# A change to a kernel

A Trainium2 kernel in Tile. Each change is traced through the code before it is run; then its result is given, and at the end why.

## The inputs

From the reference program:

~~~python
D_MODEL = 1024
BATCH = 1
SEQ = 2048
DEPTH = 1
EPS = 1e-6
N_HEADS_ATT = 8
N_KV_HEADS = 2
HEAD_DIM_ATT = 64
GROUP_SIZE = N_HEADS_ATT // N_KV_HEADS
WINDOW = 128
BLOCK = 128
N_HEADS_M = 4
HEAD_DIM_M = 128
CHUNK = 128
CONV_WIDTH = 3
ATT_Q = N_HEADS_ATT * HEAD_DIM_ATT
ATT_KV = N_KV_HEADS * HEAD_DIM_ATT
M_W = N_HEADS_M * HEAD_DIM_M
MIX_WIDTH = ATT_Q + M_W
N_GATES = 4 * N_HEADS_M
IN_SIZES = [ATT_Q, ATT_KV, ATT_KV, M_W, M_W, M_W, M_W, N_GATES]
IN_COLS = int(sum(IN_SIZES))
IN_SPLITS = [int(s) for s in np.cumsum(IN_SIZES)[:-1]]
D_FF = ((8 * D_MODEL // 3 + 255) // 256) * 256
N_MOD = 6
kernel_name = "hymba_style_attn_mlstm_encoder_layer"
_drawn_inputs = setup_inputs
def setup_inputs(seed: int = 0) -> dict:
    key = jax.random.key(seed)
    ks = jax.random.split(key, 20)
    nrm = lambda k, shape, scale: jax.random.normal(k, shape, jnp.float32) * scale
    gain = lambda k, shape: 1.0 + 0.02 * jax.random.normal(k, shape, jnp.float32)
    fb = jnp.linspace(3.0, 6.0, N_HEADS_M, dtype=jnp.float32)
    b_gates = jnp.concatenate([
        nrm(ks[8], (DEPTH, N_HEADS_M), 0.1),
        fb + nrm(ks[9], (DEPTH, N_HEADS_M), 0.1),
        nrm(ks[10], (DEPTH, N_HEADS_M), 0.1),
        fb + nrm(ks[11], (DEPTH, N_HEADS_M), 0.1),
    ], axis=-1)
    return {
        "x": nrm(ks[0], (BATCH, SEQ, D_MODEL), 1.0),
        "c": nrm(ks[1], (BATCH, D_MODEL), 1.0),
        "w_mod": nrm(ks[2], (DEPTH, D_MODEL, N_MOD * D_MODEL), D_MODEL ** -0.5),
        "b_mod": nrm(ks[3], (DEPTH, N_MOD * D_MODEL), 0.02),
        "g_norm1": gain(ks[4], (DEPTH, D_MODEL)),
        "w_in": nrm(ks[5], (DEPTH, D_MODEL, IN_COLS), D_MODEL ** -0.5),
        "conv_w": nrm(ks[6], (DEPTH, CONV_WIDTH, 2 * M_W), CONV_WIDTH ** -0.5),
        "conv_b": nrm(ks[7], (DEPTH, 2 * M_W), 0.02),
        "b_gates": b_gates,
        "sink": nrm(ks[12], (DEPTH, N_HEADS_ATT), 0.5),
        "g_attn_out": gain(ks[13], (DEPTH, ATT_Q)),
        "g_mlstm_out": gain(ks[14], (DEPTH, M_W)),
        "w_out": nrm(ks[15], (DEPTH, MIX_WIDTH, D_MODEL), MIX_WIDTH ** -0.5),
        "g_norm2": gain(ks[16], (DEPTH, D_MODEL)),
        "w_ffn_in": nrm(ks[17], (DEPTH, D_MODEL, 2 * D_FF), D_MODEL ** -0.5),
        "w_ffn_out": nrm(ks[18], (DEPTH, D_FF, D_MODEL), D_FF ** -0.5),
        "g_final": gain(ks[19], (D_MODEL,)),
    }
def setup_inputs(seed=0):
    import zlib
    import numpy as np
    out = dict(_drawn_inputs(seed))
    spreads = {}
    factors = {'g_norm1': 6.535,
     'conv_b': 200.0,
     'sink': 8.0,
     'g_attn_out': 63.798,
     'g_mlstm_out': 100.645,
     'g_norm2': 13.715,
     'g_final': 22.283}
    for name, (base, spread) in spreads.items():
        noise = np.random.default_rng([zlib.crc32(name.encode()), seed]).standard_normal(out[name].shape)
        drawn = base * np.exp(spread * noise) if base else spread * noise
        out[name] = __import__('jax').numpy.asarray(drawn.astype(out[name].dtype))
    for name, factor in factors.items():
        out[name] = (out[name] * factor).astype(out[name].dtype)
    return out
~~~

## The kernel

This version passes the check below. Parts that the changes do not touch are left out, as marked.

~~~python
# ... lines 1 to 7 stand in the diff
from concourse.masks import make_identity
from concourse._compat import with_exitstack
F32 = mybir.dt.float32
F32R = mybir.dt.float32r
BF16 = mybir.dt.bfloat16
I32 = mybir.dt.int32
AF = mybir.ActivationFunctionType
ALU = mybir.AluOpType
MUL, ADD, SUB, MAX, MIN = ALU.mult, ALU.add, ALU.subtract, ALU.max, ALU.min
PSUM = bass.MemoryType.PSUM
DRAM = bass.MemoryType.DRAM
P = 128
T = 2048
D = 1024
KT = D // P
NT = T // P
NB = T // 512
DFF = 2816
# ... lines 26 to 35 left out
):
    nc = tc.nc
    pe, dve, act, pool, sp = nc.tensor, nc.vector, nc.scalar, nc.gpsimd, nc.sync
    x, out = x[0], out[0]
    w_mod, w_in, w_out = w_mod[0], w_in[0], w_out[0]
    w_ffn_in, w_ffn_out = w_ffn_in[0], w_ffn_out[0]
    cp = ctx.enter_context(tc.tile_pool(name="const", bufs=1))
    dp = ctx.enter_context(tc.tile_pool(name="dram", bufs=1, space=DRAM))
    pp = ctx.enter_context(tc.tile_pool(name="psum", bufs=2, space=PSUM))
    def bank(tag, name):
        return pp.tile([P, 512], F32, tag=tag, name=name, bufs={"g": 2, "a": 2, "b": 1, "c": 2, "d": 1}[tag])
# ... lines 47 to 62 left out
    gate_d = dp.tile([2, D], F32, name="gate_d")
    hop_d = dp.tile([2, 7, 4, P, 512], F32, name="hop_d")
    a_d = dp.tile([2, DFF // P, P, T // 2], F32, name="a_d")
    ident = cp.tile([P, P], F32, name="ident")
    make_identity(nc, ident)
    ones_r = cp.tile([P, P], F32R, name="ones_r")
    dve.memset(ones_r.bitcast(F32), 1.0)
    ones = ones_r.bitcast(F32)
    cols = cp.tile([P, 112], F32, name="cols")
    sc_col = cp.tile([P, KT], F32, name="sc_col")
    mod = cp.tile([P, 6, KT], F32, name="mod")
    gs1 = cp.tile([P, KT], F32, name="gs1")
    gs2 = cp.tile([P, KT], F32, name="gs2")
# ... lines 76 to 78 left out
    O_C, O_G1, O_G2, O_CB, O_CW, O_BM, O_GA, O_GM = 0, 8, 16, 24, 32, 56, 104, 108
    def rsqrt(pl, v, n, d, tag, bufs=2):
        vv, hh, yi, a = (pl.tile([P, n], dt, tag=tag + i, name=tag + i, bufs=bufs)
# ... lines 82 to 86 left out
        for _ in range(3):
# ... lines 88 to 92 left out
    def pull(n=1):
        while n > 0 and fill:
            if next(fill[0], None) is None:
                fill.popleft()
            else:
                n -= 1
    def finish_fill(g):
        while any(f is g for f in fill):
            pull()
    def split(src, hi, lo):
        act.activation(hi, src, AF.Copy)
        dve.tensor_tensor(lo, src, hi.bitcast(F32), SUB)
    xs, s2s = ExitStack(), ExitStack()
    hp = ctx.enter_context(tc.tile_pool(name="big", bufs=1, side="left"))
    def big(i, name, shape=(P, 2, 512), dt=F32R):
        return hp.tile(list(shape), dt, tag=f"big{i}", name=name)
    class Kt:
        def __init__(self, n, name):
            self.t = [[big(8 * n + 4 * z + i, name) for i in range(4)] for z in range(2)]
# ... lines 112 to 125 stand in the diff
            pe.transpose(ps[:, i * P:(i + 1) * P], xt[i][:, k * P:(k + 1) * P], ident)
        act.activation(t, ps, AF.Identity, bias=shift[:, k:k + 1], scale=gs[:, k:k + 1])
    def norm_block(pl, xt, gs, shift, dst):
        normalised(pl, xt)
        for k in range(KT):
            t = pl.tile([P, 512], F32, tag="ntmp", name="ntmp", bufs=2)
            turned(t, xt, k, "bd"[k % 2], gs, shift)
            dve.tensor_copy(dst(0, k), t)
            dve.tensor_tensor(dst(1, k), t, dst(0, k).bitcast(F32), SUB)
            yield True
    wm_slots = deque(range(8, 16))
    def load_mod(m, z):
        r = []
        for k in range(0, KT, 2):
# ... lines 140 to 145 left out
    def mod_sum(pl, m, z, ws_, n_pe):
        acc = pl.tile([P, 512], F32, tag="macc", name="macc")
# ... lines 148 to 153 left out
        if n_pe:
# ... lines 155 to 158 left out
            row = pl.tile([1, 512], F32, tag="mrow", name="mrow", bufs=1)
# ... lines 160 to 172 left out
    def load_w(src, shape, gate=None):
        pl, i = wslots[0]
        wslots.rotate(-1)
        r = pl.tile([P, D], F32, tag="wraw", name="wraw", bufs=1)
        hi = pl.tile([P, D], F32R, tag=f"w{i}h", name="whi", bufs=1)
        lo = pl.tile([P, D], F32R, tag=f"w{i}l", name="wlo", bufs=1)
# ... lines 179 to 188 left out
    s1 = xs.enter_context(tc.tile_pool(name="sx", bufs=2, side="left", reuse_waits="tile"))
    with tc.tile_pool(name="sw", bufs=2, side="right", reuse_waits="tile") as sw:
# ... lines 191 to 193 left out
        wm = {(1, 0): load_mod(1, 0)}
# ... lines 195 to 197 left out
        ps = bank("a", "colps")
        pe.transpose(ps[:, :KT], c8, ident[:KT, :KT])
        cc8 = s1.tile([P, KT], F32, name="cc8", bufs=1)
        th = s1.tile([P, KT], F32, name="th", bufs=1)
        dve.tensor_copy(cc8, ps[:, :KT])
        act.activation(th, cc8, AF.Tanh, scale=0.5)
        dve.scalar_tensor_tensor(sc_col, th, 1.0, cc8, ADD, MUL)
        dve.tensor_scalar(sc_col, sc_col, 0.5, None, MUL)
        ps = bank("a", "colps")
        pe.transpose(ps[:, :112], rows, ident[:112, :112])
        dve.tensor_copy(cols, ps[:, :112])
        dve.tensor_scalar(cvw, cols[:, O_CW:O_CW + 24].rearrange("p (j k) -> p j k", j=3), 0.5, None, MUL)
        dve.tensor_scalar(cvb, cols[:, O_CB:O_CB + KT], 0.5, None, MUL)
        dve.tensor_scalar(gml, cols[:, O_GM:O_GM + HM], 0.5, None, MUL)
        dve.memset(maskb, 0.0)
        pool.affine_select(maskb[:, 0, :], maskb[:, 0, :], pattern=[[1, P]], compare_op=ALU.is_ge,
# ... lines 214 to 220 stand in the diff
            for i in range(4):
                t = (big(20 + 4 * n + i, "xt", (P, D), F32) if n in (1, 2) else
                     s1.tile([P, D], F32, tag="x4", name="xt", bufs=4))
                sp.dma_start(t, x[(4 * n + i) * P:(4 * n + i + 1) * P, :])
                r.append(t)
            return r
        NA, NV = 272, 384
        wh = sw.tile([P, KT, NA + NV], F32R, name="wnh", bufs=1)
        wl = sw.tile([P, KT, NA + NV], F32R, name="wnl", bufs=1)
        BD = (slice(0, 4), slice(4, 8))
        def start_mod(z):
            for m in (1, 0):
                if (m, z) not in wm:
                    wm[m, z] = load_mod(m, z)
# ... lines 235 to 237 left out
        def load_nat(z):
            w4 = w_in[z * 512:(z + 1) * 512].rearrange("(k p) c -> p k c", p=P)
            r = [big(16 + 4 * z, "wnr", (P, 4, 144), F32)] + [big(17 + 4 * z + i, "wnr", (P, 2, 512), F32) for i in range(2)]
# ... lines 241 to 245 left out
        def split_nat(z, r):
            ks = BD[z]
            act.activation(wh[:, ks, :144], r[0], AF.Copy)
            dve.tensor_tensor(wl[:, ks, :144], r[0], wh[:, ks, :144].bitcast(F32), SUB)
            for i in range(4):
                k, v = 4 * z + i, r[1 + i // 2][:, i % 2]
                act.activation(wh[:, k, 144:], v, AF.Copy)
                (pool, dve)[i % 2].tensor_tensor(wl[:, k, 144:], v, wh[:, k, 144:].bitcast(F32), SUB)
# ... lines 254 to 259 stand in the diff
                    lh, ll = (hT[n](s, k, slice(i * P, (i + 1) * P)) for s in (0, 1))
                    mm3(o, lh, ll, wh[:, k, cs], wl[:, k, cs], k == 0, k == KT - 1)
        gn = cp.tile([P, 2, 2, HM, NT], F32, name="gn")
        bgv = bg.rearrange("p (d y h) -> p y d h", d=2, y=2)
        xts = [load_x(0)]
# ... lines 265 to 268 left out
        deque(islice(g0, 4), 0)
        ops = {i: (bank("gga"[i], "pa"), bank("acc"[i], "pv")) for i in range(3)}
        for i in range(3):
            nat_mm(0, i, *ops[i], range(4))
        start_mod(1)
        split_nat(1, wn[1])
        deque(g0, 0)
        xts += [load_x(1), load_x(2)]
# ... lines 277 to 289 stand in the diff
                else:
                    pa, pv = bank("g", "pa"), bank("a", "pv")
                    nat_mm(n, i, pa, pv, range(KT))
                vs = sw.tile([P, KV, 2, HD], F32R, tag="vs", name="vs", bufs=1)
                va = sw.tile([P, HM, 129], F32, tag="va", name="va")
                pav = pa[:, :128].rearrange("p (k d) -> p k d", k=KV)
                act.activation(vs[:, :, 0, :], pav, AF.Copy)
                dve.tensor_tensor(vs[:, :, 1, :], pav, vs[:, :, 0, :].bitcast(F32), SUB)
                dve.tensor_tensor(gn[:, :, :, :, tt], pa[:, 128:144].rearrange("p (d y h) -> p y d h", d=2, y=2), bgv, ADD)
                act.activation(va[:, 0, :128], pa[:, 144:272], AF.Copy)
                act.activation(va[:, 1:, :128], pv[:, :384].rearrange("p (h d) -> p h d", d=128), AF.Copy)
# ... lines 301 to 306 stand in the diff
        for k in range(KT):
            for i in range(3):
                pe.matmul(ps, w[i == 2][:, k, :], hT[n](i == 1, k), start=(k == 0 and i == 0),
                          stop=(k == KT - 1 and i == 2))
                yield True
    def conv_tile(j, h, w=None):
# ... lines 313 to 315 left out
        edge = s2.tile([P, 2 * NB], F32, tag="edge", name="edge")
        prev = None
        def finish(a, n):
            t = s2.tile([P, 512], F32, tag="ctanh", name="ctanh")
# ... lines 320 to 336 left out
    def qk_att(pl, tags, j):
        w = proj_cols(C_QA + j * P)
        for n in range(NB):
            ps = bank("g", "gps")
            yield from proj_mm(ps, w, n)
            ts = slice(n * 512, (n + 1) * 512)
            hi = pl.tile([P, 512], F32R, tag=tags[0][0], name="qhi", bufs=tags[0][1])
            lo = pl.tile([P, 512], F32R, tag=tags[1][0], name="qlo", bufs=tags[1][1])
            s = 0.125 if j < 4 else 1.0
            act.activation(hi, ps, AF.Copy, scale=s)
            dve.scalar_tensor_tensor(lo, ps, s, hi.bitcast(F32), MUL, SUB)
            for i in range(2):
                rs = slice(i * 64, (i + 1) * 64)
                if j < 4:
                    sp.dma_start(qst_d[2 * j + i, 0:64, ts], hi[rs].bitcast(F32))
                    sp.dma_start(qst_d[2 * j + i, 64:128, ts], lo[rs].bitcast(F32))
                else:
                    for z in range(2):
                        sp.dma_start(kst_d[i, 0, z * 64:(z + 1) * 64, ts], hi[rs].bitcast(F32))
                        sp.dma_start(kst_d[i, 1, z * 64:(z + 1) * 64, ts], lo[rs].bitcast(F32))
    def o_tiles(heads, blocks, ws_):
        if not ws_:
            ws_.extend(proj_cols(C_OM + h * P) for h in heads)
        for n in blocks:
            for h, w in zip(heads, ws_):
                ps = bank("g", "gps")
                yield from proj_mm(ps, w, n)
                t = wp.tile([P, 512], F32, tag="oth", name="oth")
                act.activation(t, ps, AF.Tanh, scale=0.5)
                sp.dma_start(og_d[4 * n:4 * n + 4, h].rearrange("c p t -> p c t"), t.rearrange("p (c t) -> p c t", c=4))
    later = []
    def tick():
        due = [f for k, f in later if k <= 0]
# ... lines 370 to 406 stand in the diff
        eTv = eT.rearrange("p (d r) -> p d r", d=2)
        def load_v(n):
            va = s2.tile([P, 4, 129], F32, tag="mv", name="mv", bufs=2)
            sp.dma_start(va, vaug_d[n * 512:(n + 1) * 512, h, :].rearrange("(c p) d -> p c d", p=P))
            return va
        def load_qk(j, n):
            t = s2.tile([P, 512], F32, tag="mqk", name="mqk", bufs=4)
            sp.dma_start(t, qk_d[j, h, n])
            return t
        def load_bc(cc):
            bc = s2.tile([P, 4, P], F32, tag="bc", name="bc", bufs=3)
            sp.dma_start(bc.rearrange("p j t -> p (j t)"), bc_d[h, cc].rearrange("j t -> (j t)").partition_broadcast(P))
            return bc
# ... lines 420 to 428 stand in the diff
        def kv_mm(kn, vw):
            kvp = bank("b", "kvp")
# ... lines 431 to 449 stand in the diff
                else:
# ... lines 451 to 457 stand in the diff
        cf = None
        todo = None
        def scores(cc):
            n, i = divmod(cc, 4)
            if cc + 1 < NT:
                bcs[cc + 1] = load_bc(cc + 1)
            if i == 2 and n + 1 < NB:
                blk[n + 1] = (load_qk(0, n + 1), load_qk(1, n + 1), load_v(n + 1))
            qt, kt, va = blk[n]
            q_c, k_c, va_c = qt[:, i * P:(i + 1) * P], kt[:, i * P:(i + 1) * P], va[:, i, :]
            bc = bcs.pop(cc)
            ng = s2.tile([P, 2, P], F32, tag="ng", name="ng")
# ... lines 470 to 481 left out
        def products(cc, sc, qs, va_c, kv, cf):
# ... lines 483 to 511 left out
            jk = s2.tile([P, P], BF16, tag="mjk", name="mjk", bufs=1)
            act.activation(jk, hst[:, i, :], AF.Square, accum_out=ssq[:, i:i + 1])
            if i == 3:
                r = rsqrt(s2, ssq, 4, P, "mr")
                pool.tensor_tensor(hst, hst, r.unsqueeze(2).to_broadcast([P, 4, P]), MUL)
                later.append([4, lambda: store(n, hst)])
            return cn
        def store(n, hst):
            tp = bank("a", "htp")
            for i in range(4):
                pe.transpose(tp[:, i * P:(i + 1) * P], hst[:, i, :], ident)
            og = s2.tile([P, 512], F32, tag="og", name="og", bufs=1)
            act.activation(og, tp, AF.Copy, scale=gml[:, h:h + 1])
# ... lines 525 to 531 stand in the diff
                pull(nf - 3)
            if todo:
                cf = products(*todo, cf)
            todo = new
    def att_loads(bi, kv):
        k0, k1 = max(0, bi - 1), min(NT - 1, bi + 1)
        nk = k1 - k0 + 1
        ks = slice(k0 * P, (k1 + 1) * P)
        q = s3.tile([P, 4, P], F32R, tag="aq", name="aq")
        sp.dma_start(q.bitcast(F32), qst_d[kv * 4:kv * 4 + 4, :, bi * P:(bi + 1) * P].rearrange("h p t -> p h t"))
        kk = s3.tile([P, 2, 3 * P], F32R, tag="ak", name="ak")
        sp.dma_start(kk[:, :, :nk * P].bitcast(F32), kst_d[kv, :, :, ks].rearrange("z p t -> p z t"))
        v = s3.tile([P, 3, P], F32R, tag="av", name="av", bufs=4)
        sp.dma_start(v[:, :nk, :].bitcast(F32), vst_d[ks, kv].rearrange("(n p) z d -> p n (z d)", p=P))
        return bi, kv, nk, (k0 - bi + 1) * P, q, kk, v
    class Unit:
# ... lines 548 to 572 left out
        def transpose(self, i):
# ... lines 574 to 578 left out
            hi = s3.tile([P, 512], F32R, tag="apth", name="apth", bufs=3)
            lo = s3.tile([P, 512], F32R, tag="aptl", name="aptl", bufs=3)
            split(tp, hi, lo)
            self.pt.append((hi, lo))
        def values(self, i):
# ... lines 584 to 587 left out
            hi, lo = self.pt[i]
# ... lines 589 to 591 left out
                t = s3.tile([64, 512], F32, tag="at", name="at")
# ... lines 593 to 596 left out
    ps = bank("c", "gps")
# ... lines 598 to 601 left out
    dve.memset(s2.tile([P, 512], F32, tag="ctanh", name="gt3")[:, 0:1], 0.0)
# ... lines 603 to 661 left out
    act.activation(em, em, AF.Exp, scale=-1.0)
# ... lines 663 to 667 left out
    def gates_end():
        ps = bank("c", "gps2")
        for j, s in enumerate((r, wr, em)):
            pe.transpose(ps[:, j * P:(j + 1) * P], s, ident)
        for j, o in enumerate((rT, wT, eT)):
            dve.tensor_copy(o, ps[:, j * P:(j + 1) * P])
    hand = ExitStack()
    hand.enter_context(tc.manual_schedule(engines={mybir.EngineType.PE}))
    convs = [[conv_tile(j, h, w_first if h == 0 and j == 1 else None) for j in (1, 0)] for h in range(HM)]
    for h in range(HM):
        fill.extend(convs[h])
# ... lines 679 to 700 stand in the diff
    bias = s3.tile([P, HA, 3 * P], BF16, name="abias", bufs=1)
    skb = s3.tile([P, HA], F32, name="skb", bufs=1)
    nsk = s3.tile([P, HA], F32, name="nsk", bufs=1)
    sp.dma_start(skb, sink[0].partition_broadcast(P))
    dve.tensor_scalar(nsk, skb, -1.0, None, MUL)
    dd = s3.tile([P, 3 * P], F32, tag="ap", name="dd", bufs=8)
    d2 = s3.tile([P, 3 * P], F32, tag="ap", name="d2", bufs=8)
    pool.iota(dd, pattern=[[1, 3 * P]], base=-P, channel_multiplier=-1, allow_small_or_imprecise_dtypes=True)
    dve.scalar_tensor_tensor(d2, dd, -1.0, dd, MUL, MAX)
    pool.affine_select(d2, d2, pattern=[[1, 3 * P]], compare_op=ALU.is_ge, fill=-NEG, base=0, channel_multiplier=-1)
    pool.affine_select(d2, d2, pattern=[[-1, 3 * P]], compare_op=ALU.is_ge, fill=-NEG, base=2 * P, channel_multiplier=1)
# ... lines 712 to 718 stand in the diff
    wo23 = []
    lasts = [o_tiles((2, 3), (n,), wo23) for n in BO]
    fill.extend([o_tiles((h,), range(NB), []) for h in (0, 1)] + lasts)
    order = [(bi, kv) for kv in range(KV) for bi in range(NT)]
    ahead = att_loads(*order[0])
    pull(44)
    u1 = u2 = None
    for s_ in range(len(order) + 2):
        if s_ + 1 == NT:
            for g in second:
# ... lines 729 to 749 left out
    xp = ctx.enter_context(tc.tile_pool(name="xp", bufs=2, side="left", reuse_waits="tile"))
# ... lines 751 to 764 left out
    def mix_scale(tt, raw, og, xr, ss):
        ps = bank("b", "aps")
# ... lines 767 to 772 left out
        ml = mx.tile([P, KT, P], F32R, tag="ml", name="ml")
        for ks in (slice(4, 8), slice(0, 4)):
            act.activation(mh[:, ks, :], raw[:, ks, :], AF.Copy)
        for e, ks in ((pool, slice(4, 8)), (dve, slice(0, 4))):
            e.tensor_tensor(ml[:, ks, :], raw[:, ks, :], mh[:, ks, :].bitcast(F32), SUB)
        return tt, xr, mh, ml
    wo = []
    def w_out_half(j):
        js = slice(j * 512, (j + 1) * 512)
        wo.append(Kt(3 - j, f"wo{j}"))
        for k in range(0, KT, 2):
            r = xp.tile([P, 2, 512], F32, tag="xt", name="wor", bufs=4)
            sp.dma_start(r, w_out[k * P:(k + 2) * P, js].rearrange("(k p) c -> p k c", p=P))
            hi, lo = (wo[j].t[z][k // 2] for z in range(2))
# ... lines 787 to 797 stand in the diff
    finish_fill(lasts[1])
    w_out_half(1)
    while fill:
        pull()
    OPS = ("B11", "B21", "T2", "T3", "T1", "T4", "B22")
    def norm2(hh, z, tags):
        n = BO[2 * hh + z]
# ... lines 805 to 811 stand in the diff
            yield True
        if z == 0:
            for k in range(KT):
                t = new()
                turned(t, xt, k, tags[k % 2], gs2, mod[:, 3, :])
                sp.dma_start(op["B11" if k < 4 else "B21"][k % 4], t)
# ... lines 818 to 837 stand in the diff
        for u in us:
            hl = [[big(4 * u + 2 * z + i, OPS[u]) for i in range(2)] for z in range(2)]
            for i in range(2):
                hi, lo = hl[0][i], hl[1][i]
                sp.dma_start(lo.bitcast(F32), hop_d[hh, u, 2 * i:2 * i + 2].rearrange("k p t -> p k t"))
                act.activation(hi, lo.bitcast(F32), AF.Copy)
                dve.tensor_tensor(lo, lo.bitcast(F32), hi.bitcast(F32), SUB)
            yield hl
# ... lines 846 to 862 stand in the diff
                nxt = mix_scale(*mixes.popleft())
            if i == 2 and tt + 2 < NT:
                mixes.append(mix_load(TO[tt + 2]))
            if norms and i % 4 == 1 and next(norms[0], None) is None:
# ... lines 867 to 918 stand in the diff
                ps = bank(banks[0], "fp")
                banks.rotate(-1)
                w, (hi, lo) = ws_[u], hop[u]
                for k in range(4):
                    ks = slice(k * P, (k + 1) * P)
                    mm3(ps, w[:, 0, ks], w[:, 1, ks], hi[k // 2][:, k % 2, :], lo[k // 2][:, k % 2, :], k == 0, k == 3)
                return ps
            s1_, g0, t0, u2, u3, up1, t1 = (ot(n) for n in ("s1", "g0", "t0", "u2", "u3", "up1", "t1"))
            act.activation(s1_, prod(0), AF.Copy)
            dve.tensor_tensor(g0, prod(1), s1_, ADD)
            act.activation(t0, g0, AF.Tanh, scale=0.5)
            dve.scalar_tensor_tensor(g0, t0, 1.0, g0, ADD, MUL)
            dve.tensor_tensor(u2, prod(2), s1_, ADD)
# ... lines 932 to 934 left out
            dve.tensor_tensor(u2, p5, u2, ADD)
            dve.tensor_tensor(u3, u3, prod(5), SUB)
            pool.tensor_tensor(u3, u3, g0, MUL)
            sp.dma_start(a_d[hh, j, :, 0:512], u3)
            dve.tensor_tensor(u2, prod(6), u2, ADD)
            act.activation(t1, u2, AF.Tanh, scale=0.5)
# ... lines 941 to 947 stand in the diff
                ws_ = nxt_w
                if hh == 0 or j + 1 < NJ:
                    nxt_w = weights((j + 1) % NJ)
                pair(hh, j, ws_, hop)
                for _ in range(2):
                    if hh == 0 and j > 0 and norms and next(norms[0], None) is None:
                        norms.popleft()
            if hh == 0:
                assert not norms
                hop = list(load_ops(1, range(7)))
        g2h = wp.tile([P, D], F32, tag="wraw", name="g2h", bufs=1)
        sp.dma_start(g2h, gate_d[1].partition_broadcast(P))
        dve.tensor_scalar(g2h, g2h, 0.5, None, MUL)
        gfb = [ff.tile([P, 512], F32, tag="sf", name="gfb", bufs=2) for _ in range(2)]
# ... lines 962 to 965 left out
            return (wp, ff)[m].tile([P, 512], F32, tag=("oth", "tm")[m], name=name, bufs=1)
        def load_w2(k):
            def new(i, name):
                s_ = 2 * k + i - 4
                if s_ < 0:
                    return xp.tile([P, D], F32R, tag="xt", name=name, bufs=4)
                return big(s_, name, (P, D)) if s_ < 28 else ring_tile(name, (P, D))
            hi, lo = new(0, "w2h"), new(1, "w2l")
# ... lines 974 to 980 left out
        def load_a(t0, nt, k):
            hh, o = divmod(t0 * P, T // 2)
# ... lines 983 to 989 left out
        for nt in (3, 3, 2, 3, 3, 2):
# ... lines 991 to 1008 left out
            for i in range(nt):
                for k, a in enumerate(tail):
                    mms(i, NJ - KL + k, a)
                tt = TO[t0 + i]
# ... lines 1013 to 1015 left out
                for m in range(2):
                    ms = slice(m * 512, (m + 1) * 512)
                    xh = xp.tile([P, 512], F32, tag="n2", name="xh", bufs=5)
                    sp.dma_start(xh, x1_d[ts, ms])
                    tm = half_tile(m, "tm")
# ... lines 1021 to 1033 left out
def kernel(**inputs):
# ... lines 1035 to 1041 left out
    for name in _INS:
        a = _np.ascontiguousarray(inputs[name])
        arrays[f"in_{name}_dram"] = a
        args.append(nc.dram_tensor(f"in_{name}_dram", a.shape, _mybir.dt.from_np(a.dtype), kind="ExternalInput").ap())
    for i, (shape, dtype) in enumerate(_OUTS):
        dt = _mybir.dt.from_np(_np.dtype(dtype))
        args.append(nc.dram_tensor(f"out_{i}_dram", shape, dt, kind="ExternalOutput").ap())
# ... lines 1049 to 1053 left out
~~~

## The check

Each version is built for the chip and then run in the instruction-level simulator with its race detector on. The run must end, and the outputs must be finite and agree with the reference within bounds. A version can fail by a data race, a semaphore race, a deadlock, NaN or inf, wrong values, a read of memory that it has not written, or a refusal by the build. The simulator fills memory that was never written with NaN and refuses most reads of bytes that still belong to an earlier tile. Tile gives a tile its slot at its first write; tiles of one tag take their slots in the order in which the code first writes them, while other ready work may be reordered; a deadlock over slots is found when the kernel is built.

## Change 1, to the kernel above

~~~diff
--- before.py
+++ after.py
@@ -1,7 +1,7 @@
 import math
 from collections import deque
 from contextlib import ExitStack
-from itertools import islice
+from itertools import chain, islice
 import concourse.bass as bass
 import concourse.tile as tile
 from concourse import mybir
@@ -112,14 +112,17 @@
         def __call__(self, z, k, sl=slice(None)):
             return self.t[z][k // 2][:, k % 2, sl]
     hT = []
-    def normalised(pl, xt):
+    def normalised(pl, xt, on_act=False):
         ssq = pl.tile([P, 4], F32, tag="ssq", name="ssq")
         for i in range(4):
             jk = pl.tile([P, D], BF16, tag="junk", name="junk", bufs=1)
             act.activation(jk, xt[i], AF.Square, accum_out=ssq[:, i:i + 1])
         r = rsqrt(pl, ssq, 4, D, "rs")
         for i in range(4):
-            dve.tensor_scalar(xt[i], xt[i], r[:, i:i + 1], None, MUL)
+            if on_act:
+                act.activation(xt[i], xt[i], AF.Copy, scale=r[:, i:i + 1])
+            else:
+                dve.tensor_scalar(xt[i], xt[i], r[:, i:i + 1], None, MUL)
     def turned(t, xt, k, tag, gs, shift):
         ps = bank(tag, "trn")
         for i in range(4):
@@ -214,7 +217,7 @@
                            fill=NEG, base=0, channel_multiplier=-1)
         pool.affine_select(maskb[:, 1, :], maskb[:, 1, :], pattern=[[-1, P]], compare_op=ALU.is_ge,
                            fill=NEG, base=0, channel_multiplier=1)
-        bg = s1.tile([P, 16], F32, name="bg", bufs=1)
+        bg = sw.tile([P, 16], F32, name="bg", bufs=1)
         sp.dma_start(bg, b_gates[0].partition_broadcast(P))
         def load_x(n):
             r = []
@@ -254,6 +257,35 @@
         def norm1(n, xt):
             hT.append(Kt(n, f"hT{n}"))
             return norm_block(s1, xt, gs1, mod[:, 0, :], hT[n])
+        wrow = deque(["big24", "big25", "big26", "big27"])
+        def mod_row(m):
+            for z in range(2):
+                acc = sw.tile([P, 512], F32, tag="macc", name="macc", bufs=1)
+                for k in range(0, KT, 2):
+                    w = (hp if "b" in wrow[0] else sw if "m" in wrow[0] else wp).tile([P, 2, 512], F32, tag=wrow[0], name="wmod", bufs=1)
+                    wrow.rotate(-1)
+                    sp.dma_start(w, w_mod[k * P:(k + 2) * P, m * D + z * 512:m * D + (z + 1) * 512]
+                                 .rearrange("(k p) c -> p k c", p=P))
+                    for i in range(2):
+                        if k + i == 0:
+                            dve.tensor_scalar(acc, w[:, 0, :], sc_col[:, 0:1], None, MUL)
+                        else:
+                            dve.scalar_tensor_tensor(acc, w[:, i, :], sc_col[:, k + i:k + i + 1], acc, MUL, ADD)
+                hi = sw.tile([P, 512], F32R, tag="macch", name="macch", bufs=1)
+                lo = sw.tile([P, 512], F32R, tag="maccl", name="maccl", bufs=1)
+                split(acc, hi, lo)
+                yield True
+                ps = bank("c", "modrow")
+                pe.matmul(ps, ones_r, hi, start=True, stop=False)
+                pe.matmul(ps, ones_r, lo, start=False, stop=True)
+                row = sw.tile([P, 512], F32, tag="macch", name="mrow", bufs=1)
+                act.activation(row, ps, AF.Copy)
+                for k in range(4):
+                    rk = row[:, k * P:(k + 1) * P]
+                    dve.tensor_tensor_reduce(out=rk, in0=rk, in1=ident, op0=MUL, op1=ADD, scale=1.0, scalar=0.0,
+                                             accum_out=mod[:, m, 4 * z + k:4 * z + k + 1])
+            o = O_BM + m * KT
+            dve.tensor_tensor(mod[:, m, :], mod[:, m, :], cols[:, o:o + KT], ADD)
         def nat_mm(n, i, pa, pv, ks):
             for o, cs in ((pa[:, :NA], slice(0, NA)), (pv[:, :NV], slice(NA, NA + NV))):
                 for k in ks:
@@ -277,13 +309,21 @@
         for n in range(NB):
             if n + 1 < NB:
                 deque(norm1(n + 1, xts[n + 1] if n < 2 else load_x(3)), 0)
-            else:
+            if n == 1:
+                vecs = mod_row(2)
+            if n + 2 == NB:
+                deque(vecs, 0)
+                wrow = deque(["w1h", "w1l", "wm0", "wm1"])
                 xs.close()
                 wp = ctx.enter_context(tc.tile_pool(name="w", bufs=1, side="left", reuse_waits="tile"))
                 wslots.extend([(wp, 0), (wp, 1)])
+                vecs = chain.from_iterable(mod_row(m) for m in range(3, 6))
+            if n + 1 == NB:
                 w_first = proj_cols(C_KM)
             for i in range(4):
                 tt = 4 * n + i
+                if n:
+                    next(vecs, None)
                 if n == 0 and i < 3:
                     pa, pv = ops[i]
                     nat_mm(n, i, pa, pv, range(4, KT))
@@ -301,6 +341,10 @@
                 pool.memset(va[:, :, 128:129], 1.0)
                 sp.dma_start(vst_d[tt * P:(tt + 1) * P], vs.bitcast(F32))
                 sp.dma_start(vaug_d[tt * P:(tt + 1) * P], va)
+        deque(vecs, 0)
+        dve.scalar_tensor_tensor(gs2, mod[:, 4, :], 1.0, cols[:, O_G2:O_G2 + KT], ADD, MUL)
+        sp.dma_start(gate_d[0].rearrange("(k p) -> p k", p=P), mod[:, 2, :])
+        sp.dma_start(gate_d[1].rearrange("(k p) -> p k", p=P), mod[:, 5, :])
     s2 = s2s.enter_context(tc.tile_pool(name="s2", bufs=2, side="right", reuse_waits="tile"))
     rT, wT, eT, dec = (s2.tile([P, P], F32, name=n, bufs=1) for n in ("rT", "wT", "eT", "dec"))
     def proj_mm(ps, w, n):
@@ -370,37 +414,7 @@
         later[:] = [[k - 1, f] for k, f in later if k > 0]
         for f in due:
             f()
-    def mod_steps(m):
-        for z in range(2):
-            acc = s2.tile([P, 512], F32, tag="macc", name="macc", bufs=1)
-            for k in range(KT):
-                w = s2.tile([P, 512], F32, tag="wmod", name="wmod")
-                sp.dma_start(w, w_mod[k * P:(k + 1) * P, m * D + z * 512:m * D + (z + 1) * 512])
-                if k == 0:
-                    dve.tensor_scalar(acc, w, sc_col[:, 0:1], None, MUL)
-                else:
-                    dve.scalar_tensor_tensor(acc, w, sc_col[:, k:k + 1], acc, MUL, ADD)
-                if k < KT - 1:
-                    yield True
-            hi = s2.tile([P, 512], F32R, tag="macch", name="macch", bufs=1)
-            lo = s2.tile([P, 512], F32R, tag="maccl", name="maccl", bufs=1)
-            split(acc, hi, lo)
-            later.append([4, lambda z=z, hi=hi, lo=lo: mod_row(m, z, hi, lo)])
-            yield True
-    def mod_row(m, z, hi, lo):
-        ps = bank("a", "modrow")
-        pe.matmul(ps, ones_r, hi, start=True, stop=False)
-        pe.matmul(ps, ones_r, lo, start=False, stop=True)
-        row = s2.tile([P, 512], F32, tag="macch", name="mrow", bufs=1)
-        act.activation(row, ps, AF.Copy)
-        for k in range(4):
-            rk = row[:, k * P:(k + 1) * P]
-            dve.tensor_tensor_reduce(out=rk, in0=rk, in1=ident, op0=MUL, op1=ADD, scale=1.0, scalar=0.0,
-                                     accum_out=mod[:, m, 4 * z + k:4 * z + k + 1])
-        if z:
-            o = O_BM + m * KT
-            dve.tensor_tensor(mod[:, m, :], mod[:, m, :], cols[:, o:o + KT], ADD)
-    def mlstm(h, mods, nb, nf):
+    def mlstm(h, nb, nf):
         DS = float(128 ** -0.5)
         row = lambda d, cc: d * 64 + h * NT + cc
         cb = s2.tile([P, NT, 129], F32, tag="cb", name="cb", bufs=1)
@@ -420,9 +434,9 @@
         def k_chunk(k_c, va_c, d, cc):
             tp = bank("a", "ktp")
             pe.transpose(tp[:, :P], k_c, ident)
-            kn = s2.tile([P, P], F32, tag="kn", name="kn", bufs=2)
+            kn = s2.tile([P, P], F32, tag="kn", name="kn", bufs=3)
             act.activation(kn, tp[:, :P], AF.Copy)
-            vw = s2.tile([P, 129], F32, tag="vw", name="vw", bufs=2)
+            vw = s2.tile([P, 129], F32, tag="vw", name="vw", bufs=3)
             rr = row(d, cc)
             act.activation(vw, va_c, AF.Copy, scale=wT[:, rr:rr + 1])
             return kn, vw
@@ -431,19 +445,18 @@
             pe.matmul(kvp[:, :129], kn, vw, start=True, stop=True)
             return kvp
         blk = {}
-        todo = None
+        todo = deque()
         blk[NB - 1] = (load_qk(1, NB - 1), load_v(NB - 1))
-        for cc in list(range(NT - 1, 0, -1)) + [0]:
+        for cc in list(range(NT - 1, 0, -1)) + [0, 0]:
             tick()
             n, i = divmod(cc, 4)
             if i == 2 and n:
                 blk[n - 1] = (load_qk(1, n - 1), load_v(n - 1))
-            new = None
             if cc:
-                new = (cc, *k_chunk(blk[n][0][:, i * P:(i + 1) * P], blk[n][1][:, i, :], 1, cc))
+                todo.append((cc, *k_chunk(blk[n][0][:, i * P:(i + 1) * P], blk[n][1][:, i, :], 1, cc)))
                 pull(nb - nb // 2)
-            if todo:
-                c_, kn, vw = todo
+            if len(todo) > (2 if cc else 1) or (todo and not cc):
+                c_, kn, vw = todo.popleft()
                 kvp = kv_mm(kn, vw)
                 if c_ == NT - 1:
                     dve.tensor_copy(cb[:, c_ - 1, :], kvp[:, :129])
@@ -451,7 +464,6 @@
                     rr = row(1, c_)
                     dve.scalar_tensor_tensor(cb[:, c_ - 1, :], cb[:, c_, :], dec[:, rr:rr + 1], kvp[:, :129], MUL, ADD)
                 pull(nb // 2)
-            todo = new
         blk = {0: (load_qk(0, 0), load_qk(1, 0), load_v(0))}
         out_ = {}
         bcs = {0: load_bc(0)}
@@ -525,7 +537,6 @@
             sp.dma_start(mxm_d[h, 4 * n:4 * n + 4].rearrange("c p t -> p c t"), og.rearrange("p (c t) -> p c t", c=4))
         for cc in range(NT + 1):
             tick()
-            next(mods, None)
             new = None
             if cc < NT:
                 new = scores(cc)
@@ -679,22 +690,19 @@
     pull(165)
     gates_end()
     tags2 = (("cacc", 3), ("ctanh", 2))
-    first = [qk_att(s2, tags2, j) for j in (4, 0, 1)]
+    first = [qk_att(s2, tags2, j) for j in (4, 0, 1, 2)]
     fill.extend(first)
     for h in range(HM):
         for g in convs[h]:
             finish_fill(g)
-        pull(40)
-        mlstm(h, mod_steps(2 + h), 3, 7)
+        pull(60)
+        mlstm(h, 3, 8)
     for _ in range(6):
         tick()
         pull(4)
     for g in first:
         finish_fill(g)
     assert not fill and not later
-    dve.scalar_tensor_tensor(gs2, mod[:, 4, :], 1.0, cols[:, O_G2:O_G2 + KT], ADD, MUL)
-    sp.dma_start(gate_d[0].rearrange("(k p) -> p k", p=P), mod[:, 2, :])
-    sp.dma_start(gate_d[1].rearrange("(k p) -> p k", p=P), mod[:, 5, :])
     s2s.close()
     s3s, mxs = ExitStack(), ExitStack()
     s3 = s3s.enter_context(tc.tile_pool(name="s3", bufs=2, side="right", reuse_waits="tile"))
@@ -712,7 +720,7 @@
     for h in range(HA):
         dve.tensor_scalar(bias[:, h, :], d2, -(2.0 ** -(h + 1)), None, MUL)
     tags3 = (("qhi", 2), ("qlo", 2))
-    second = [qk_att(s3, tags3, j) for j in (2, 3)]
+    second = [qk_att(s3, tags3, j) for j in (3,)]
     fill.extend(second)
     BO = tuple(reversed(range(NB)))
     TO = [4 * n + i for n in BO for i in range(4)]
@@ -787,11 +795,12 @@
             pool.tensor_tensor(r, r, g1b[:, js].unsqueeze(1).to_broadcast([P, 2, 512]), MUL)
             act.activation(hi, r, AF.Copy)
             dve.tensor_tensor(lo, r, hi.bitcast(F32), SUB)
+            pull(11)
     finish_fill(lasts[0])
     g1b = wp.tile([P, D], F32, tag="wraw", name="g1b", bufs=1)
     sp.dma_start(g1b, gate_d[0].partition_broadcast(P))
     mixes = deque([mix_load(TO[0])])
-    pull(24)
+    pull(12)
     nxt = mix_scale(*mixes.popleft())
     mixes.append(mix_load(TO[1]))
     w_out_half(0)
@@ -805,7 +814,8 @@
         xt = [xp.tile([P, D], F32, tag="xt", name="x1t", bufs=4) for _ in range(4)]
         for i in range(4):
             sp.dma_start(xt[i], x1_d[(4 * n + i) * P:(4 * n + i + 1) * P, :])
-        normalised(xp, xt)
+        normalised(xp, xt, True)
+        e = dve if hh else pool
         op = {o: hop_d[hh, i] for i, o in enumerate(OPS)}
         new = lambda: xp.tile([P, 512], F32, tag="n2", name="n2", bufs=5)
         for _ in range(4):
@@ -818,20 +828,25 @@
                 yield True
         else:
             for k in range(4):
-                b11, b21, b12, b22, t3 = (new() for _ in range(5))
+                if hh == 0:
+                    (b11, b21), (b12, b22) = ((w[:, 0, :], w[:, 1, :]) for w in (
+                        wp.tile([P, 2, 512], F32, tag=f"w{i}{'hl'[k % 2]}", name="n2w", bufs=1) for i in range(2)))
+                else:
+                    b11, b21, b12, b22 = (new() for _ in range(4))
+                t3 = new()
                 sp.dma_start(b11, op["B11"][k])
                 sp.dma_start(b21, op["B21"][k])
                 turned(b12, xt, k, tags[0], gs2, mod[:, 3, :])
                 yield True
                 turned(b22, xt, k + 4, tags[1], gs2, mod[:, 3, :])
                 sp.dma_start(op["B22"][k], b22)
-                dve.tensor_tensor(t3, b22, b12, SUB)
+                e.tensor_tensor(t3, b22, b12, SUB)
                 sp.dma_start(op["T3"][k], t3)
                 dve.tensor_tensor(b12, b12, b11, SUB)
                 sp.dma_start(op["T1"][k], b12)
                 dve.tensor_tensor(b11, b22, b12, SUB)
                 sp.dma_start(op["T2"][k], b11)
-                dve.tensor_tensor(b21, b11, b21, SUB)
+                e.tensor_tensor(b21, b11, b21, SUB)
                 sp.dma_start(op["T4"][k], b21)
                 yield True
     def load_ops(hh, us):
@@ -846,17 +861,61 @@
     def out_proj(tt, xr, mh, ml):
         for j in range(2):
             js = slice(j * 512, (j + 1) * 512)
-            po = bank("g", "ops")
+            po = bank("ga"[j], "ops")
             for k in range(KT):
                 mm3(po, mh[:, k, :], ml[:, k, :], wo[j](0, k), wo[j](1, k), k == 0, k == KT - 1)
                 yield True
             dve.tensor_tensor(xr[:, js], xr[:, js], po, ADD)
         sp.dma_start(x1_d[tt * P:(tt + 1) * P, :], xr)
+    ring = deque([("w", f"w{i}{z}") for i in range(2) for z in "hl"] + [("big", f"big{i}") for i in range(28, 32)]
+                 + [("ff", f"r{i}") for i in range(4)])
+    pools = {"w": wp, "big": hp}
+    def ring_tile(name, shape=(P, 2, 512)):
+        pl, tag = ring[0]
+        ring.rotate(-1)
+        return pools[pl].tile(list(shape), F32R, tag=tag, name=name, bufs=1)
+    def weights(j, early=False):
+        v = lambda t: t.rearrange("p (k c) -> p k c", c=P)
+        w11, w12, s2_, s3_, s1_, w22, s4_ = (ring_tile(n) for n in ("A11", "A12", "S2", "S3", "S1", "A22", "S4"))
+        g = wp.tile([P, D], F32, tag="wraw", name="graw", bufs=1)
+        a21 = wp.tile([P, 512], F32, tag="oth", name="A21", bufs=1)
+        a22 = (xp.tile([P, 512], F32, tag="junk", name="A22r", bufs=1) if early else
+               pools["ff"].tile([P, 512], F32, tag="tm", name="A22r", bufs=1))
+        cg, cu = (slice(o + j * P, o + (j + 1) * P) for o in (0, DFF))
+        sp.dma_start(v(g), w_ffn_in[:, cg].rearrange("(k p) c -> p k c", p=P))
+        sp.dma_start(v(a21), w_ffn_in[0:512, cu].rearrange("(k p) c -> p k c", p=P))
+        sp.dma_start(v(a22), w_ffn_in[512:1024, cu].rearrange("(k p) c -> p k c", p=P))
+        a11, a12 = g[:, :512], g[:, 512:]
+        def part(t, f, e):
+            act.activation(t[:, 0, :], f, AF.Copy)
+            e.tensor_tensor(t[:, 1, :], f, t[:, 0, :].bitcast(F32), SUB)
+        def comb(f, g, op):
+            t = (xp.tile([P, 512], F32, tag="n2", name="sf", bufs=5) if early else
+                 pools["ff"].tile([P, 512], F32, tag="sf", name="sf", bufs=2))
+            pool.tensor_tensor(t, f, g, op)
+            return t
+        f1 = comb(a21, a22, ADD)
+        f2 = comb(f1, a11, SUB)
+        part(w11, a11, dve)
+        part(s1_, f1, dve)
+        part(w12, a12, dve)
+        f3 = comb(a11, a21, SUB)
+        part(s2_, f2, dve)
+        f4 = comb(a12, f2, SUB)
+        part(s3_, f3, dve)
+        part(w22, a22, pool)
+        part(s4_, f4, dve)
+        return w11, w12, s2_, s3_, s1_, w22, s4_
     norms = deque()
+    hop = []
     for tt in range(NT):
         fill.append(out_proj(*nxt))
         if tt in (5, 9):
             norms.append(norm2(0, (tt - 5) // 4, "cd"))
+        if tt == NT - 1:
+            assert not norms
+            hop.extend(load_ops(0, range(4)))
+            nxt_w = weights(0, True)
         for i in range(16):
             pull(1)
             if i == 0 and mixes:
@@ -867,52 +926,13 @@
                 norms.popleft()
         while fill:
             pull()
-    while norms:
-        for _ in norms.popleft():
-            pass
-    hop = list(load_ops(0, range(7)))
+    hop.extend(load_ops(0, range(4, 7)))
     hand.close()
     mxs.close()
     with tc.tile_pool(name="ff", bufs=1, side="right", reuse_waits="tile") as ff:
         NJ = DFF // P
-        ring = deque([(hp, f"big{i}") for i in range(28, 32)] + [(wp, f"w{i}{z}") for i in range(2) for z in "hl"]
-                     + [(ff, f"r{i}") for i in range(4)])
-        def ring_tile(name, shape=(P, 2, 512)):
-            pl, tag = ring[0]
-            ring.rotate(-1)
-            return pl.tile(list(shape), F32R, tag=tag, name=name, bufs=1)
         def ot(name, shape=(P, 512), dt=F32):
             return ff.tile(list(shape), dt, tag="ot", name=name, bufs=8)
-        def weights(j):
-            v = lambda t: t.rearrange("p (k c) -> p k c", c=P)
-            w11, w12, s2_, s3_, s1_, w22, s4_ = (ring_tile(n) for n in ("A11", "A12", "S2", "S3", "S1", "A22", "S4"))
-            g = wp.tile([P, D], F32, tag="wraw", name="graw", bufs=1)
-            a21 = wp.tile([P, 512], F32, tag="oth", name="A21", bufs=1)
-            a22 = ff.tile([P, 512], F32, tag="tm", name="A22r", bufs=1)
-            cg, cu = (slice(o + j * P, o + (j + 1) * P) for o in (0, DFF))
-            sp.dma_start(v(g), w_ffn_in[:, cg].rearrange("(k p) c -> p k c", p=P))
-            sp.dma_start(v(a21), w_ffn_in[0:512, cu].rearrange("(k p) c -> p k c", p=P))
-            sp.dma_start(v(a22), w_ffn_in[512:1024, cu].rearrange("(k p) c -> p k c", p=P))
-            a11, a12 = g[:, :512], g[:, 512:]
-            def part(t, f, e):
-                act.activation(t[:, 0, :], f, AF.Copy)
-                e.tensor_tensor(t[:, 1, :], f, t[:, 0, :].bitcast(F32), SUB)
-            def comb(f, g, op):
-                t = ff.tile([P, 512], F32, tag="sf", name="sf", bufs=2)
-                pool.tensor_tensor(t, f, g, op)
-                return t
-            f1 = comb(a21, a22, ADD)
-            f2 = comb(f1, a11, SUB)
-            part(w11, a11, dve)
-            part(s1_, f1, dve)
-            part(w12, a12, dve)
-            f3 = comb(a11, a21, SUB)
-            part(s2_, f2, dve)
-            f4 = comb(a12, f2, SUB)
-            part(s3_, f3, dve)
-            part(w22, a22, pool)
-            part(s4_, f4, dve)
-            return w11, w12, s2_, s3_, s1_, w22, s4_
         banks = deque("gaca")
         def pair(hh, j, ws_, hop):
             def prod(u):
@@ -941,7 +961,7 @@
             dve.scalar_tensor_tensor(u2, t1, 1.0, u2, ADD, MUL)
             pool.tensor_tensor(up1, up1, u2, MUL)
             sp.dma_start(a_d[hh, j, :, 512:1024], up1)
-        nxt_w = weights(0)
+        pools["ff"] = ff
         norms = deque([norm2(1, 0, "bd"), norm2(1, 1, "bd")])
         for hh in range(2):
             for j in range(NJ):
~~~

### Trace

1. Hunks in order.
   - `chain` is imported.
   - `normalised` gains `on_act`.
   - `bg` moves from `s1` to `sw`.
   - `wrow` and the generator `mod_row` are added: tags big24..27, then w1h, w1l, wm0, wm1; `macc`, `macch`, `maccl` in `sw`; bank "c".
   - The NB loop steps `vecs` and closes `xs` at n=2 instead of n=3.
   - `gs2` and `gate_d` are written earlier; `mod_steps` and the old `mod_row` go.
   - `kn`, `vw` go from 2 to 3 bufs, and `todo` becomes a deque.
   - `qk_att` j=2 moves to `first`; pull counts change; `pull(11)` enters `w_out_half`.
   - `norm2` uses ACT and Pool, and w{0,1}{h,l} tiles for hh=0.
   - `out_proj` alternates banks g and a.
   - `ring` and `weights` move out, with an `early` form; `load_ops` splits 4 + 3 at tt=15.

2. `normalised(..., True)`: `act.activation(xt[i], xt[i], AF.Copy, scale=r[:, i:i + 1])`. This is the same product with a per-partition fp32 scale, in SBUF. ACTIVATE takes a `[P,1]` scale. `r` comes from another engine, and Tile emits that wait. Closed.

3. Does anything use `s1` after the earlier `xs.close()`? At n=2, `norm1(3, load_x(3))` is drained first. At n=3 there is no norm. `bg`, read by every tt, now lives in `sw`. Left order is `hp`, `s1`, then `wp` after the close. Closed.

4. Do big24..27 hold something live when `mod_row(2)` runs? `load_x(1)` put xt in big24..27, consumed by `norm1(1)` at n=0. `load_x(2)` is in big28..31. At n=1, `Kt(2)` takes big16..23. During n=1 the four `next(vecs, None)` give: z=0 loads; z=0 row plus z=1 loads; z=1 row and bias add; None. Four [P,2,512] tiles per z fill the four tags once. `Kt(3)` (big24..31) is written at n=2, afterwards. No overlap.

5. `wrow` is rebound in the enclosing function, so the closure sees the new deque. Pool choice: "big24" contains b, giving `hp`; "wm0" contains m, giving `sw`; "w1h" gives `wp`, which exists by then. At n=1 `wp` is not evaluated.
   - At n=3 `w_first = proj_cols(C_KM)` takes slot (wp, 0) if `wslots` was empty, as its only printed extend suggests. So w0h/w0l hold `w_first` and w1h/w1l serve the mod rows.
   - The next load into slot 1 is written after `deque(vecs, 0)`. Even another order only gives a slot wait.

6. `mod_row` arithmetic: k=0,2,4,6 with i=0,1 covers rows 0..1023, and `w[:, i, :]` matches `sc_col[:, k+i]`. `acc` is split to hi/lo, and `ones_r` sums the partitions in one two-matmul group opened with start. `mrow` reuses `macch` after the matmuls read hi. The diagonal reduce writes mod columns 4z..4z+3. The bias add follows both z.
   - Three modules give 6 yields; 8 nexts at n=2,3 plus `deque(vecs, 0)` finish them.
   - Then `gs2` reads mod 4, and `gate_d` reads mod 2 and mod 5, all written. Module 3 is complete before `norm2`. Closed.

7. Space, since the sum is near the limit, for the first stage.
   - `hp` is 32*4096 = 131072. Printed `cp` tiles are about 3952 if `maskb` is [P,2,P] fp32.
   - `sw`: wnh+wnl 2*20992 = 41984, vs 1024, va 4128, bg 64, macc/macch/maccl 6144, wm0/wm1 8192, giving 61536.
   - `s1`: x4 16384, junk 2048, ntmp 4096, and `mod_sum`'s macc 4096 and mrow 2048 if there, with small ones about 29000. Total about 225500.
   - With `wp` instead of `s1`: 16384+4096+2048 = 22528, total about 219100.
   - The Trainium skill's SBUF page gives 229376 active and about 212992 after the descriptor scratch.
   - The passing mLSTM phase already adds up to: hp+cp+wp 157552; rT..dec 2048, cb 8256, mv 4128, mqk 8192, bc 6144, ng 2048, og 2048, macc trio 6144, wmod 4096, cacc 6144, ctanh 4096, kn/vw about 2100. That is about 213000 before `hst` and the scores tiles, so it is above 212992. The build's limit for this kernel is therefore above 212992. The scratch may be smaller here.
   - Under 229376 the new total fits by about 3.8 KB before omitted tiles. This stays a real but unproved risk.

8. A second doubt: `mod_sum` uses tag "macc" in `pl` with the pool's bufs, while `mod_row` uses "macc" in `sw` with bufs=1. The callers' `pl` is in left-out lines, so no finding.

9. State loop: cc=15, 14 append; at 13 the length is 3 and 15 is popped; at 12 the third slot is reused after `kv_mm` of 15. Middle: cc=8 pops 10. At cc=1, pop 3; first 0: length 2 > 1, pop 2; second 0: pop 1, writing `cb[:, 0, :]`. Each `cb[:, c_]` is written before it is read. Three live `kn`/`vw` match bufs=3. The doubled 0 never loads, since i=0. Closed.

10. `qk_att` j=2 writes qst heads 4 and 5, for kv=1, used from s_=16. It now finishes in `first`; j=3 finishes through `second` when `s_ + 1 == NT`. `finish_fill` drains `first`, so `assert not fill` holds. Six ticks clear delay-4 entries.

11. `w_out_half(0)` writes big24..31 (hT[3]). Could a later pull read hT[3]? `lasts[0]` is n=3 and is finished. `finish_fill(lasts[1])` stands before `w_out_half(1)`, so `lasts[1]` (hT[2]) is done before `w_out_half(1)` overwrites big16..23. `lasts[2]` and `lasts[3]` read hT[1] and hT[0]. Held.

12. `norm2(0,1)` puts b11,b21 in w0h or w0l and b12,b22 in w1h or w1l. `wo23`, the previous owner, ended with `while fill`. k and k+2 share tags, and k's readers precede. Pool operands b22, b12, t3, b11, b21 are all SBUF, as they must be since GpSimd cannot access PSUM. Values are unchanged.

13. Is `assert not norms` met at tt=15? Four steps per tt. The first norm has 12 yields over tt=5..7 and ends at tt=8. The second runs tt=9..11 and ends at tt=12. Yes. `hop_d` is then complete for `load_ops`.

14. At tt=15 `load_ops(0, range(4))` takes big0..15, the old hT[0], hT[1], whose readers are done. u=4..6 takes big16..27, occupied by `wo`, and is emitted after the last out_proj.
   - `weights(0, True)` takes w0h..w1l and big28..30. big28..31 are `wo[0].t[1]`, still read by out_proj(15), whose matmuls are emitted later. Does this lock?
   - Write S1 to big28 waits for those PE matmuls. They need `mh`, `ml` made by `mix_scale` at tt=14, the wo tiles, and banks g/a freed by DVE adds. None needs S1, A22 or S4.
   - Only PE is under `manual_schedule`; ACT, DVE and Pool work not ready is passed over, so `dve.tensor_tensor(xr...)` can go ahead.
   - Early f1..f4 need four n2 slots of 5, all free; junk is 2 KiB both ways. `wraw` (g1b) and `oth` are free.
   - The loop `nxt_w = weights(...)` before `pair` with 12 ring tags and 7 tiles makes the same kind of wait, with two tags owned by the current j. No cycle.

15. `weights(1)` takes big31, r0..r3, w0h, w0l; `pools["ff"] = ff` is set first. Bank a for j=1 has two slots and its own group with start at k=0; `mix_scale` uses b and `norm2` uses c, d. Closed.

16. Weighing: no ordering, value or slot fault follows from the printed lines. The riskiest new access is S1/A22/S4 onto live `wo[0]` slots, closed by out_proj(15) depending on nothing behind them. The remaining doubt is the unseen part of the first stage's space and the shared "macc" tag. The forecast is that it passes.

Verdict before the run: it passes the check (chance of passing: 77 in 100).

### Result

The version passed the check.

## Why change 1 passed

A near version deadlocked:

~~~text
DeadlockException: Deadlock detected!
Tile wmod_1605 (needed by I-1606, InstDMACopy from kernel.py::264) is waiting for a slot of tag 'w0h' of pool 'w' (bufs=1); all of that tag's slots are held by whi_1581.
Tile wmod_1609 (needed by I-1610, InstDMACopy from kernel.py::264) is waiting for a slot of tag 'w0l' of pool 'w' (bufs=1); all of that tag's slots are held by wlo_1582.
Tile macc_1686 (needed by I-1689, InstTensorScalarPtr from kernel.py::268) is waiting for a slot of tag 'macc' (without tag= or offset=, a tile's tag is its name) of pool 'sw' (bufs=1); all of that tag's slots are held by macc_1596.
[cut]
~~~

From that version to this one (the hunks that bear on the fault; 11 others are left out):

~~~diff
--- before.py
+++ after.py
@@ -255,10 +258,10 @@
             hT.append(Kt(n, f"hT{n}"))
             return norm_block(s1, xt, gs1, mod[:, 0, :], hT[n])
-        wrow = deque([f"w{i}{z}" for i in range(2) for z in "hl"] + [f"wm{i}" for i in range(2)])
+        wrow = deque(["big24", "big25", "big26", "big27"])
         def mod_row(m):
             for z in range(2):
                 acc = sw.tile([P, 512], F32, tag="macc", name="macc", bufs=1)
                 for k in range(0, KT, 2):
-                    w = (sw if "m" in wrow[0] else wp).tile([P, 2, 512], F32, tag=wrow[0], name="wmod", bufs=1)
+                    w = (hp if "b" in wrow[0] else sw if "m" in wrow[0] else wp).tile([P, 2, 512], F32, tag=wrow[0], name="wmod", bufs=1)
                     wrow.rotate(-1)
                     sp.dma_start(w, w_mod[k * P:(k + 2) * P, m * D + z * 512:m * D + (z + 1) * 512]
@@ -307,14 +310,18 @@
             if n + 1 < NB:
                 deque(norm1(n + 1, xts[n + 1] if n < 2 else load_x(3)), 0)
+            if n == 1:
+                vecs = mod_row(2)
             if n + 2 == NB:
+                deque(vecs, 0)
+                wrow = deque(["w1h", "w1l", "wm0", "wm1"])
                 xs.close()
                 wp = ctx.enter_context(tc.tile_pool(name="w", bufs=1, side="left", reuse_waits="tile"))
                 wslots.extend([(wp, 0), (wp, 1)])
-                vecs = chain.from_iterable(mod_row(m) for m in range(2, 6))
+                vecs = chain.from_iterable(mod_row(m) for m in range(3, 6))
             if n + 1 == NB:
                 w_first = proj_cols(C_KM)
             for i in range(4):
                 tt = 4 * n + i
-                if n + 2 >= NB:
+                if n:
                     next(vecs, None)
                 if n == 0 and i < 3:
~~~

The weight slots were the easiest place to break. At n=3, `w_first = proj_cols(C_KM)` fills a hi/lo pair that stays live until its conv matmuls, which are written after the NB loop and `deque(vecs, 0)`.

The near version rotated the rows over `f"w{i}{z}"` for both i, plus wm0 and wm1. Its message names the pair: wmod_1605 waits for w0h, held by whi_1581, and wmod_1609 waits for w0l, held by wlo_1582. macc_1686 then waits behind macc_1596, an accumulator that those loads feed. The rest of the cycle is cut. Likely the releasing conv work is ordered behind the rows, or needs `s2` space that `sw` still holds.

Here `wrow = deque(["w1h", "w1l", "wm0", "wm1"])` keeps rows off the pair that `w_first` takes. Module 2 runs earlier in big24..27. `load_x(1)` there is consumed at n=0, and `Kt(3)` is written only at n=2, after the four `next(vecs, None)` calls of n=1 have finished the module. The deciding rule comes from the message and the stated slot rule: with bufs=1, a new tile waits for the old one's last reader, and that reader must not depend on the waiter.

The early `weights(0, True)` also waits, on big28..30, but out_proj(15) needs none of its results.

The trace in hindsight. The forecast was right. Step 5 decided it: it put `w_first` in w0h/w0l and the rows in w1h/w1l. The near version's message shows a `whi`/`wlo` pair in w0h/w0l, a placement of `w_first` that had rested partly on left-out lines; the rows' tags are read from the new `wrow`.

False in step 5: "Even another order only gives a slot wait". The near version's wait on w0h became a deadlock.

Step 7's "above 212992" is narrow: in raw bytes, with the padding of slots not counted, its listed items add to 212952 (kn/vw are 2056), 40 below. Adding the printed `edge` (64) gives 213016, so the conclusion stands.

False in step 9: "at 12 the third slot is reused". Chunk 12 reuses the slot of chunk 15, the first.

Step 16 ranked S1/A22/S4 above the w0 pair, the one that broke nearby. The pass settles the space doubt and step 8's shared "macc" doubt for this build. It says nothing about a chip (not run).

To carry over. When a side stream borrows single-buffer weight tags, list which tags hold an operand whose readers are written after that stream must finish and may depend on it, and keep the stream's rotation off them.
